# Transformer block: differential and sparse attention, gated merge, product-key expert layer

A Trainium2 kernel in Tile, and a series of changes to it. Each change is traced through the code, then its result is given.

A `Stream` object loads weight tiles over the sync queue into three `raw` slots, splits each but the `w1` tiles into high and low F32R parts, nearly all on ScalarE and VectorE, and hands nearly all of them to `step` in plan order. Each `step` takes one job, flushes postponed evacuations, spends credit on queued attention slots, splits ahead and then issues the projection matmuls into the four `acc` banks. Attention units run as a staged pipeline over the `lg`, `tp` and `pv` banks: a stage's `pre` reads what the stage before wrote, and its `post` writes the next banks. After the merge and output projections come layer norm, top-k key selection and the expert layer with `u` and `v`. Tracked dependencies and the slot counts of each tag order the engines.

## The inputs

The reference program's inputs, by name, type and shape:

~~~text
x: float32 [1, 256, 2048]
w_in: float32 [1, 2048, 9776]
da_lam_q: float32 [1, 2, 64]
da_lam_k: float32 [1, 2, 64]
da_subln_g: float32 [1, 128]
cmp_pe_k: float32 [1, 32, 64]
cmp_w1_k: float32 [1, 2048, 256]
cmp_w2_k: float32 [1, 256, 64]
cmp_pe_v: float32 [1, 32, 64]
cmp_w1_v: float32 [1, 2048, 256]
cmp_w2_v: float32 [1, 256, 64]
w_branch_da: float32 [1, 1024, 2048]
w_branch_nsa: float32 [1, 1024, 2048]
w_out: float32 [1, 2048, 2048]
ln1_g: float32 [1, 2048]
ln1_b: float32 [1, 2048]
peer_wq: float32 [1, 2048, 1024]
peer_subkey1: float32 [1, 128, 64]
peer_subkey2: float32 [1, 128, 64]
peer_u: float32 [1, 16384, 2048]
peer_v: float32 [1, 16384, 2048]
ln2_g: float32 [1, 2048]
ln2_b: float32 [1, 2048]
rel_bias: float32 [32, 24]
~~~

## The kernel

This version passes the check below. Parts that the changes do not touch are left out, as marked.

~~~python
import math
from contextlib import ExitStack
import numpy as np
import concourse.bass as bass
import concourse.tile as tile
from concourse import mybir
from concourse._compat import with_exitstack
F32 = mybir.dt.float32
F32R = mybir.dt.float32r
F16 = mybir.dt.float16
U32 = mybir.dt.uint32
I32 = mybir.dt.int32
AF = mybir.ActivationFunctionType
OP = mybir.AluOpType
AX = mybir.AxisListType
PSUM = bass.MemoryType.PSUM
DRAM = bass.MemoryType.DRAM
S = 256
D = 2048
KT = 16
HALF = 1024
ALPHA = 2.0 ** 0.25
EPS = 1e-5
BIG = 3.0e38
NEG = -1e30
NCB = 15
NCAND = 50
I2 = 128
GSCALE = 2.0 ** 14
GCOST = 1.2
WARM = 14
CHUNKS = (
    ("qd0", "T", 512), ("qd1", "T", 512), ("kd0", "T", 512), ("kd1", "T", 512),
    ("vd0", "N", 512), ("vd1", "N", 512), ("cc", "T", 512), ("kk", "T", 512),
# ... lines 35 to 38 left out
CAND_SEGS = ((0, 1, 16), (1, 1, 8), (2, 1, 5), (3, 1, 4), (4, 1, 3), (5, 3, 2), (8, 8, 1))
def dap(t, offset, ap):
    return bass.AP(tensor=t.tensor, offset=t.offset + offset, ap=ap)
class Stream:
    def __init__(self, nc, pool, nraw, nsplit):
        self.nc = nc
        self.pool = pool
        self.nraw = nraw
        self.nsplit = nsplit
        self.jobs = []
        self.raw = {}
        self.parts = {}
        self.loaded = 0
        self.split_to = 0
        self.pos = 0
        self.cap = None
        self.depth = 2
    def add(self, src, width, kind="split", dest=None, into=None):
        self.jobs.append((src, width, kind, dest, into))
    def load_to(self, n):
        while self.loaded < min(n, len(self.jobs)):
            src, width, _, _, t = self.jobs[self.loaded]
            if t is None:
                t = self.pool.tile([128, HALF], F32, name="raw", bufs=self.nraw)
            self.nc.sync.dma_start(t[:, :width], src)
            self.raw[self.loaded] = t
            self.loaded += 1
    def split_upto(self, n, sub=None):
        sub = sub or self.nc.vector
        while self.split_to < min(n, len(self.jobs), self.cap or n):
            i = self.split_to
            self.load_to(i + 1)
            _, width, kind, dest, _ = self.jobs[i]
            raw = self.raw.pop(i)
            if kind == "split":
                his, los = [], []
                nb = 1 if width <= 512 else 2
                w = width // nb
                for b in range(nb):
                    hi = self.pool.tile([128, 512], F32R, name="hi", bufs=self.nsplit)
                    lo = self.pool.tile([128, 512], F32R, name="lo", bufs=self.nsplit)
                    r = raw[:, b * w:b * w + w]
                    self.nc.scalar.copy(hi[:, :w], r)
                    sub.tensor_tensor(lo[:, :w], r, hi[:, :w].bitcast(F32), op=OP.subtract)
                    his.append(hi[:, :w])
                    los.append(lo[:, :w])
                self.parts[i] = (his, los)
            elif kind == "dest":
                hv, lv = dest()
                self.nc.scalar.copy(hv, raw[:, :width])
                sub.tensor_tensor(lv, raw[:, :width], hv.bitcast(F32), op=OP.subtract)
                self.parts[i] = None
            else:
                self.parts[i] = (raw,)
            self.split_to += 1
    def take(self):
        i = self.pos
        self.pos += 1
        self.split_upto(i + 1)
        return self.parts.pop(i)
    def ahead(self):
        self.split_upto(self.pos + self.depth)
        self.load_ahead()
    def load_ahead(self):
        n, free = self.split_to, self.nraw
        while n < len(self.jobs) and (free or self.jobs[n][4] is not None):
            free -= self.jobs[n][4] is None
            n += 1
        self.load_to(n)
@with_exitstack
def block_kernel(ctx, tc, x, xT, w_in, rel_bias, onehot, lamq, lamk, subln_g, pe, w1, w2k, w2v, cmask,
                 wbda, wbnsa, wout, ln1_gT, ln1_bT, ln1_g, ln1_b, wq, subk, u, v, ln2_g, ln2_b, out):
    nc = tc.nc
    V, A, PE, GP = nc.vector, nc.scalar, nc.tensor, nc.gpsimd
    ctx.enter_context(tc.manual_schedule())
    const = ctx.enter_context(tc.tile_pool(name="const", bufs=1))
    stream = ctx.enter_context(tc.tile_pool(name="stream", bufs=3))
    dram = ctx.enter_context(tc.tile_pool(name="dram", bufs=1, space=DRAM))
    psctx = ExitStack()
    ps = psctx.enter_context(tc.tile_pool(name="ps", bufs=1, space=PSUM))
    W = Stream(nc, stream, 3, 6)
    deferred = []
    late = []
    slots = []
    state = {"c": 0.0}
    def flush(every=False):
        for q in (deferred, late) if every else (deferred,):
            for f in q:
                f()
            q.clear()
    def step(fn, credit=1.0):
        part = W.take()
        flush()
        now, late[:] = list(late), []
        state["c"] = min(state["c"] + credit, 2.0)
        post = None
        while credit and slots and state["c"] > 0 and post is None:
            cost, pre, post = slots.pop(0)
            state["c"] -= cost
            if pre:
                pre()
        for f in now:
            f()
        W.ahead()
        fn(*(part or ()))
        if post:
            post()
    def drain():
        flush(True)
        while slots:
            _, pre, post = slots.pop(0)
            if pre:
                pre()
            if post:
                post()
            flush()
    def bg(cost, pre, post=None):
        slots.append((cost, pre, post))
    def bank(name, bufs):
        return ps.tile([128, 512], F32, name=name, bufs=bufs)
    def mm(o, a, b, start, stop):
        PE.matmul(o, a, b, start=start, stop=stop, skip_group_check=True)
    def mm_T(bk, his, los, mh, ml, k0, klast):
        for a, (h, l) in enumerate(zip(his, los)):
            k = k0 + a
            for cb in range(4):
# ... lines 165 to 168 left out
                mm(o, l[:, cs], mh[:, k, :], False, k == klast)
    def mm_N(bk, his, los, sh, sl, k0, tiles, kfirst=0, klast=15):
        for a, (h, l) in enumerate(zip(his, los)):
            k = k0 + a
            for t in tiles:
                ts = slice(128 * t, 128 * t + 128)
                mm(bk[t], sh[:, k, ts], h, k == kfirst, False)
                mm(bk[t], sh[:, k, ts], l, False, False)
                mm(bk[t], sl[:, k, ts], h, False, k == klast)
    def halves(pair):
        return [[t[:, 0:512], t[:, 512:1024]] for t in pair]
    def identity(pool):
        t = pool.tile([128, 128], F32, name="ident")
        GP.memset(t, 0.0)
        GP.affine_select(out=t, in_=t, compare_op=OP.not_equal, fill=1.0, base=0,
                         pattern=[[-1, 128]], channel_multiplier=1)
        return t
    eps = const.tile([128, 1], F32, name="eps")
    V.memset(eps, EPS)
    bias_d = dram.tile([24, 383], F32, name="bias_d")
    skew_d = dram.tile([24, 128, 383], F32, name="skew_d")
    h_d = dram.tile([128, 2, D], F32, name="h_d")
    act_d = dram.tile([I2 // 2, 128, 512], F32, name="act_d")
    pL = ExitStack()
    lp = pL.enter_context(tc.tile_pool(name="lp", bufs=1))
    ident = identity(lp)
    warm = bank("tp", 1)
    for _ in range(WARM):
        mm(warm[:, 0:128], ident, ident, True, True)
    pX = ExitStack()
    xp = pX.enter_context(tc.tile_pool(name="xp", bufs=1))
    pA = ExitStack()
    xhi = xp.tile([128, KT, S], F32R, name="xhi")
    xlo = xp.tile([128, KT, S], F32R, name="xlo")
    def x_job(k, n):
        W.add(dap(xT, k * S, [[KT * S, 128], [1, n * S]]), n * S, "dest",
              lambda: [t[:, k:k + n, :].rearrange("p a b -> p (a b)") for t in (xhi, xlo)],
              xraw[:, k * S:(k + n) * S])
        plan.append(("x", None, 0, 0, n // 4))
    xraw = lp.tile([128, KT * S], F32, name="gn")
    plan = []
    off = 0
    for name, form, width in CHUNKS:
        for j in range(8):
            if off == 0:
                x_job(0, 2)
                for b in range(2):
                    W.add(dap(w_in, 512 * b, [[1024, 128], [1, 512]]), 512)
                    plan.append((name, form, width, 0, b))
                x_job(2, 2)
            else:
                if name == "qd0" and j % 2 == 0:
                    x_job(2 * j, 4)
                W.add(dap(w_in, off, [[2 * width, 128], [1, 2 * width]]), 2 * width)
                plan.append((name, form, width, j, 0))
            off += 256 * width
            if name == "qn1":
                W.add(dap(w1, j * 128 * 1024, [[1024, 128], [1, 1024]]), 1024, "raw")
                plan.append(("w1", None, j // 4, j % 4, 0))
    for n in range(4):
        for br, wt in ((0, wbda), (1, wbnsa)):
            for j in range(4):
                W.add(dap(wt, (n * 4 + j) * 128 * 1024, [[1024, 128], [1, 1024]]), 1024)
    hold = {}
    for n in range(4):
        for j in range(8):
            W.add(dap(wout, (n * 8 + j) * 128 * 1024, [[1024, 128], [1, 1024]]), 1024,
                  *(("dest", lambda j=j: hold[j]) if n == 3 and j < 6 else ()))
    for n in range(2):
        for j in range(8):
            W.add(dap(wq, (n * 8 + j) * 128 * 1024, [[1024, 128], [1, 1024]]), 1024,
                  *(("dest", lambda: hold["q"]) if n == 0 and j == 3 else ()))
    for i2 in range(I2):
        for j in range(2):
            W.add(dap(u, (2 * i2 + j) * 128 * 1024, [[1024, 128], [1, 1024]]), 1024)
    W.load_ahead()
    ap_ = pA.enter_context(tc.tile_pool(name="attn", bufs=1))
    early = lp.tile([128, 4096], F32, name="gd")
    relb = ap_.tile([64, 24], F32, name="relb")
    oneh = early[0:64, 0:383]
    GP.memset(relb, NEG)
    GP.dma_start(relb[0:32, :], rel_bias)
    GP.dma_start(oneh, onehot)
    brow = early[0:24, 384:767]
    def bias_mm():
        bps = bank("lg", 2)
        PE.matmul(bps[0:24, 0:383], relb, oneh, start=True, stop=True)
        deferred.append(lambda: V.tensor_copy(brow, bps[0:24, 0:383]))
    def bias_skew(k):
        if k == 0:
            nc.sync.dma_start(bias_d, brow)
        else:
            nc.sync.dma_start(skew_d[6 * k - 6:6 * k],
                              dap(bias_d, 383 * 6 * (k - 1), [[383, 6], [0, 128], [1, 383]]))
# ... lines 263 to 268 left out
    def bcast(dst, src, n):
        GP.dma_start(dst, dap(src, 0, [[0, 128], [1, n]]))
    lq = early[:, 768:896]
    lk = early[:, 896:1024]
    gsub = ap_.tile([128, 128], F32, name="gsub")
# ... lines 274 to 276 left out
    cm = ap_.tile([128, 2, 2, NCB], F32, name="cm")
    GP.dma_start(cm, cmask)
    pet = ap_.tile([128, 2, 16], F32, name="pet")
    GP.dma_start(pet, pe)
    w2ks = ap_.tile([128, 2, 128], F32, name="w2ks")
    w2vs = ap_.tile([128, 2, 64], F32, name="w2vs")
# ... lines 283 to 285 left out
    nlam = ap_.tile([128, 1], F32, name="nlam")
    lsum = ap_.tile([128, 2], F32, name="lsum")
    lam_init = 0.8 - 0.6 * math.exp(0.0)
    def lam():
        V.tensor_tensor(lq, lq, lk, op=OP.mult)
        V.tensor_reduce(out=lsum, in_=lq.rearrange("p (a b) -> p a b", a=2), op=OP.add, axis=AX.X)
        A.activation(lsum, lsum, AF.Exp)
        V.tensor_tensor(nlam, lsum[:, 1:2], lsum[:, 0:1], op=OP.subtract)
        V.tensor_scalar(nlam, nlam, -lam_init, None, op0=OP.add)
    bg(1, lam)
    qdT = ap_.tile([128, 8, S], F32, name="qdT")
    kdT = ap_.tile([128, 8, S], F32, name="kdT")
    qs = [ap_.tile([128, 8, S], F32R, name=f"qs{i}") for i in range(2)]
    vd = ap_.tile([128, 2, 1024], F32, name="vd")
    khi = ap_.tile([128, 4, 2, S], F32R, name="khi")
    klo = ap_.tile([128, 4, 2, S], F32R, name="klo")
    vm = ap_.tile([128, 2, 560], F32, name="vm")
    cT = early[:, 1024:2048].rearrange("p (a s) -> p a s", a=4)
    AT = [early[:, 2048 + 1024 * i:2048 + 1024 * i + 960].rearrange("p (a g c) -> p a g c", a=16, g=4)
          for i in range(2)]
    gt = {}
    hidK = ap_.tile([128, 2, 4, NCB], F32, name="hidK")
    hidV = ap_.tile([128, 2, 4, 4, 32], F32, name="hidV")
    kcT = ap_.tile([128, 4, 2, 16], F32, name="kcT")
    vcb = ap_.tile([128, 4, 256], F32, name="vcb")
    on = lp.tile([128, 2, D], F32, name="r1")
# ... lines 312 to 314 left out
    gsig = ap_.tile([128, 2, 48], F32, name="gsig")
# ... lines 316 to 318 left out
    def evac_T(name, acc, *bs):
        for b in bs:
# ... lines 321 to 336 left out
            elif name[0] == "g":
                nm = "gd" if name[1] < "4" else "gn"
                if nm not in gt:
                    gt[nm] = lp.tile([128, KT, S], F32, name=nm)
                k = 4 * (int(name[1]) % 4) + 2 * b
                A.copy(gt[nm][:, k:k + 2, :], src)
            elif name == "kk":
                for o in range(2):
                    here, there = slice(64 * o, 64 * o + 64), slice(64 - 64 * o, 128 - 64 * o)
                    A.copy(khi[here, o::2, b, :], src[here])
                    V.tensor_tensor(klo[here, o::2, b, :], src[here], khi[here, o::2, b, :].bitcast(F32),
                                    op=OP.subtract)
                    for kt in (khi, klo):
                        GP.tensor_copy(kt[there, o::2, b, :], kt[here, o::2, b, :])
            else:
                A.copy(cT[:, 2 * b:2 * b + 2, :], src)
        if name == "cc" and 1 in bs:
            for i, (kv, g) in enumerate([(kv, g) for kv in range(2) for g in range(4)]):
                slots.insert(i, (0.6, lambda kv=kv, g=g: build_AT(kv, g), None))
    def evac_N(name, width, acc):
        for t in range(2):
            dst = vd if name[1] == "d" else vm
            k = int(name[2]) * width
            A.copy(dst[:, t, k:k + width], acc[t][:, :width])
        if name == "vm1":
            A.activation(gsig, vm[:, :, 512:560], AF.Exp, scale=-1.0)
            V.tensor_scalar(gsig, gsig, 1.0, None, op0=OP.add)
            V.reciprocal(gsig, gsig)
    def build_AT(kv, g):
        src = cT[64 * (g % 2):64 * (g % 2) + 64, 2 * kv + g // 2, :]
        for jj in range(2):
            s = bass.AP(tensor=src.tensor, offset=src.offset + jj, ap=[list(src.ap[0]), [2, 16], [16, NCB]])
            V.tensor_tensor(AT[kv][64 * jj:64 * jj + 64, :, g, :], s,
                            pet[64 * jj:64 * jj + 64, kv, :, None].to_broadcast([64, 16, NCB]), op=OP.add)
    tbs = {}
    def load_tb(h):
        if h < 24 and h not in tbs:
            t = ap_.tile([128, S], F32, name="tb", bufs=4)
            GP.dma_start(t, dap(skew_d, h * 128 * 383 + 127, [[382, 128], [1, S]]))
            tbs[h] = t
    units = [("da", h) for h in range(8)] + [(br, h) for h in range(16) for br in ("slc", "win")]
    ust = {}
    def u_logits(un):
        kind, h = un
        st = ust.setdefault(un, {})
        if kind == "da":
            load_tb(h)
            load_tb(h + 1)
# ... lines 385 to 405 left out
    def u_softmax(un):
# ... lines 407 to 411 left out
        nm = ap_.tile([128, 4], F32, name="nm", bufs=3)
        sm = ap_.tile([128, 4], F32, name="sm", bufs=6)
        st["P"] = []
        for m, lg in enumerate(st["lg"]):
            P = ap_.tile([128, 384], F32, name="P", bufs=4)
# ... lines 417 to 423 left out
        rs = ap_.tile([128, 4], F32, name="rs", bufs=6)
        V.reciprocal(rs[:, 0:2 * n], sm[:, 0:2 * n])
        if kind == "da":
            c = ap_.tile([128, 2], F32, name="cda", bufs=3)
# ... lines 428 to 441 left out
    def u_trans(un):
        st = ust[un]
        tp = bank("tp", 1)
        P = st["P"][0]
        for b in range(3):
            PE.transpose(tp[:, 128 * b:128 * b + 128], P[:, 128 * b:128 * b + 128], ident)
        st["tp"] = tp
    def u_evac(un):
        st = ust[un]
        wt = ap_.tile([128, 384], F32, name="wt", bufs=3)
        if un[1] % 2 == 0:
            A.copy(wt, st["tp"][:, 0:384])
        else:
            V.tensor_copy(wt, st["tp"][:, 0:384])
        st["wt"] = wt
    def u_pv(un):
        kind, h = un
        st = ust[un]
        if kind == "da":
            n, vv, c0 = 128, vd, h * 128
        else:
            n, vv, c0 = 64, vm, (0 if kind == "slc" else 256) + (h // 4) * 64
        pv = bank("pv", 1)
        wt = st["wt"]
        mm(pv[:, n:2 * n], wt[:, 0:128], vv[:, 0, c0:c0 + n], True, False)
        mm(pv[:, n:2 * n], wt[:, 128:256], vv[:, 1, c0:c0 + n], False, True)
        mm(pv[:, 0:n], wt[:, 256:384], vv[:, 0, c0:c0 + n], True, True)
        st["pv"] = pv
    def u_out(un):
        kind, h = un
        st = ust.pop(un)
        rs, pv = st["rs"], st["pv"]
        for t in range(2):
            r = rs[:, 1 - t:2 - t]
            if kind == "da":
                V.tensor_scalar(o_sb[:, t, h * 128:h * 128 + 128], pv[:, t * 128:t * 128 + 128], r, None, op0=OP.mult)
            else:
                d = n_sb[:, t, h * 64:h * 64 + 64]
                V.scalar_tensor_tensor(d, pv[:, t * 64:t * 64 + 64], r, d, op0=OP.mult, op1=OP.add)
    def pipeline(us, pace):
        n = len(us)
        for k in range(n + 5):
            def pre(k=k):
                if 0 <= k - 1 < n:
                    u_softmax(us[k - 1])
                if 0 <= k - 3 < n:
                    u_evac(us[k - 3])
                if 0 <= k - 5 < n:
                    u_out(us[k - 5])
            def post(k=k):
                if 0 <= k < n:
                    u_logits(us[k])
                if 0 <= k - 2 < n:
                    u_trans(us[k - 2])
                if 0 <= k - 4 < n:
                    u_pv(us[k - 4])
            if pace < 2:
                bg(pace, pre, post)
            else:
                bg(1, pre)
                bg(pace - 1, None, post)
    def da_finish():
        st = {}
        def squares(t):
            if t == 0:
                st["sq"] = ap_.tile([128, 2, 1024], F32, name="vd")
                st["ss"] = ap_.tile([128, 2, 8], F32, name="ss")
            sq = st["sq"][:, t, :]
            V.tensor_tensor(sq, o_sb[:, t, :], o_sb[:, t, :], op=OP.mult)
            V.tensor_reduce(out=st["ss"][:, t, :], in_=sq.rearrange("p (h e) -> p h e", h=8), op=OP.add, axis=AX.X)
        def rms():
            ss = st["ss"]
            A.activation(ss, ss, AF.Sqrt, scale=1.0 / 128.0, bias=eps)
            V.reciprocal(ss, ss)
            V.tensor_scalar(ss, ss, 1.0 - lam_init, None, op0=OP.mult)
        def scale(t):
            ov = o_sb[:, t, :].rearrange("p (h e) -> p h e", h=8)
            V.tensor_tensor(ov, ov, st["ss"][:, t, :, None].to_broadcast([128, 8, 128]), op=OP.mult)
            V.tensor_tensor(ov, ov, gsub[:, None, :].to_broadcast([128, 8, 128]), op=OP.mult)
        bg(2, lambda: squares(0))
        bg(2, lambda: squares(1))
        bg(1, rms)
        bg(2, lambda: scale(0))
        bg(2, lambda: scale(1))
    def to_T(src, hi, lo):
        def part(b):
            tp = bank("tp", 1)
            for a in range(2):
                for t in range(2):
                    PE.transpose(tp[:, 256 * a + 128 * t:256 * a + 128 * t + 128],
                                 src[:, t, (2 * b + a) * 128:(2 * b + a) * 128 + 128], ident)
            def ev():
                tv = tp.rearrange("p (a s) -> p a s", a=2)
                A.copy(hi[:, 2 * b:2 * b + 2, :], tv)
                V.tensor_tensor(lo[:, 2 * b:2 * b + 2, :], tv, hi[:, 2 * b:2 * b + 2, :].bitcast(F32),
                                op=OP.subtract)
            deferred.append(ev)
        return part
    hps = {}
    def w1_step(kv, j, raw):
        if j == 0:
            hps[kv] = bank("acc", 4)
        wv = raw.rearrange("p (a n) -> p a n", a=4)
        for a in range(4):
            jt = 4 * j + a
            for b in range(2):
                mm(hps[kv][:, 64 * b:64 * b + 60], wv[:, a, 128 * b:128 * b + 128],
                   AT[kv][:, jt, :, :], jt == 0 and b == 0, jt == 15)
        if j == 3:
            late.append(lambda: w1_evac(kv))
    def w1_evac(kv):
        src = hps[kv][:, 0:128].rearrange("p (b n) -> p b n", b=2)[:, :, 0:60]
        if kv == 0:
            A.activation(hidK, src.rearrange("p b (g c) -> p b g c", g=4), AF.Gelu_apprx_tanh)
        else:
            hv = ap_.tile([128, 2, 60], F32, name="hv")
            A.activation(hv, src, AF.Gelu_apprx_tanh)
            for b in range(2):
                V.tensor_copy(hidV[:, b, :, :, 0:NCB],
                              hv[:, b, :].rearrange("p (g c) -> p g c", g=4)[:, :, None, :]
                              .to_broadcast([128, 4, 4, NCB]))
    def cmp_kv():
        p = bank("tp", 1)
        for b in range(2):
            mm(p[:, 0:60], w2ks[:, b, :], hidK[:, b, :, :], b == 0, b == 1)
        for g in range(4):
            for b in range(2):
                mm(p[:, 64 + 64 * g:128 + 64 * g], hidV[:, b, g, :, :], w2vs[:, b, :], False, b == 1)
        def ev():
            for o in range(2):
                here = slice(64 * o, 64 * o + 64)
                V.tensor_copy(kcT[here, :, o, 0:NCB], p[here, 0:60].rearrange("p (g c) -> p g c", g=4))
            for r in range(4):
                V.tensor_copy(vcb[32 * r:32 * r + 32, :, 64 * r:64 * r + 64],
                              p[32 * r:32 * r + 32, 64:320].rearrange("p (g d) -> p g d", g=4))
        deferred.append(ev)
    cst = {}
    def cmp_logits():
        lg = bank("lg", 2)
        for t in range(2):
            for hp in range(8):
                mm(lg[:, t * 256 + hp * 32:t * 256 + hp * 32 + 32],
                   qnT[:, hp // 4, hp % 4, t * 128:t * 128 + 128], kcT[:, hp // 2, :, :], True, True)
        cst["lg"] = lg.rearrange("p (t h c) -> p t h c", t=2, h=16)
    def cmp_softmax():
        Pc = ap_.tile([128, 2, 16, 32], F32, name="hidV")
        GP.memset(Pc, 0.0)
        mx = ap_.tile([128, 2, 16], F32, name="cmx")
# ... lines 590 to 610 left out
    def cmp_trans(t):
        tp = bank("tp", 1)
        for b in range(4):
            PE.transpose(tp[:, 128 * b:128 * b + 128],
                         cst["P"][:, t, 4 * b:4 * b + 4, :].rearrange("p a b -> p (a b)"), ident)
        def ev():
            cw = ap_.tile([128, 512], F32, name="cw")
            A.copy(cw, tp)
            cst["w"] = cw
        deferred.append(ev)
    def cmp_pv(t, b):
        pv = bank("pv", 1)
        for a in range(2):
            g = 2 * b + a
            mm(pv[:, 256 * a:256 * a + 256], cst["w"][:, 128 * g:128 * g + 128], vcb[:, g, :], True, True)
        def ev():
            V.tensor_tensor(n_sb[:, t, 512 * b:512 * b + 512].rearrange("p (h d) -> p h d", h=8),
                            pv.rearrange("p (h d) -> p h d", h=8),
                            cst["r"][:, t, 8 * b:8 * b + 8, None].to_broadcast([128, 8, 64]), op=OP.mult)
        deferred.append(ev)
    parts = {}
    def parts_of(nm, tags):
        parts[nm] = [ap_.tile([128, 8, S], F32R, name=tag) for tag in tags]
    acc = {}
    for name, form, width, j, half in plan:
        if name == "x":
            step(lambda: None, half)
            continue
        if name == "w1":
            step(lambda raw, kv=width, jj=j: w1_step(kv, jj, raw), 0)
            continue
        if name == "cc" and j == 1:
            pipeline(units[:8], 2.9)
            da_finish()
            bg(1, lambda: parts_of("a", ("qdT", "kdT")))
            for b in range(4):
                bg(1, None, lambda b=b: to_T(o_sb, *parts["a"])(b))
        if name == "g0" and j == 0:
# ... lines 649 to 653 left out
                bg(1, None, lambda t=t: cmp_trans(t))
                for b in range(2):
                    bg(1, None, lambda t=t, b=b: cmp_pv(t, b))
            pipeline(units[8:], 1)
            bg(1, lambda: parts_of("n", ("qs0", "vd")))
            for b in range(4):
                bg(1, None, lambda b=b: to_T(n_sb, *parts["n"])(b))
        if form == "T":
            def fn(hi, lo, j=j, half=half):
                if j == 0 and half == 0:
                    acc["b"] = [bank("acc", 4) for _ in range(2)]
                mm_T(acc["b"], hi, lo, xhi, xlo, 2 * j + half, 15)
            step(fn, 0.5 if name == "qd0" and j == 0 else 1)
            if j == 7:
                def ev(name=name, b=acc["b"]):
                    evac_T(name, b, 0)
                    late.append(lambda: evac_T(name, b, 1))
                late.append(ev)
        else:
            def fn(hi, lo, j=j, width=width):
                if j == 0:
                    acc["b"] = [bank("acc", 4) for _ in range(2)]
                mm_N([b[:, :width] for b in acc["b"]], hi, lo, xhi, xlo, 2 * j, (0, 1))
# ... lines 677 to 679 left out
    mhi = xp.tile([128, KT, S], F32R, name="xhi")
    mlo = xp.tile([128, KT, S], F32R, name="xlo")
    def gates(nm, n, b):
        return gt[nm][:, 4 * n + 2 * b:4 * n + 2 * b + 2, :]
    def sigmoids(nm, n):
        g = gt[nm][:, 4 * n:4 * n + 4, :]
        A.activation(g, g, AF.Sigmoid)
    def merge_a(n, bk):
        sigmoids("gd", n)
        for b in range(2):
            gd = gates("gd", n, b)
            V.tensor_tensor(gd, bk[b].rearrange("p (a s) -> p a s", a=2), gd, op=OP.mult)
    def merge_b(n, bk, b):
        gd, gn = gates("gd", n, b), gates("gn", n, b)
        V.tensor_tensor(gn, bk[b].rearrange("p (a s) -> p a s", a=2), gn, op=OP.mult)
        V.tensor_tensor(gd, gd, gn, op=OP.add)
    def merge_parts(n, b):
        k = 4 * n + 2 * b
        gd = gates("gd", n, b)
        A.copy(mhi[:, k:k + 2, :], gd)
        V.tensor_tensor(mlo[:, k:k + 2, :], gd, mhi[:, k:k + 2, :].bitcast(F32), op=OP.subtract)
    def merge(n, bk):
        bg(1, lambda: [sigmoids("gn", n), merge_b(n, bk, 0)])
        bg(1, lambda: [merge_b(n, bk, 1), merge_parts(n, 0)])
        bg(1, lambda: merge_parts(n, 1))
    for n in range(4):
        for br in range(2):
            bk = [bank("acc", 4) for _ in range(2)]
            if n == 0 and br == 1:
                drain()
            shi, slo = parts["a" if br == 0 else "n"]
            for j in range(4):
                def fn(hi, lo, j=j):
                    mm_T(bk, hi, lo, shi, slo, 2 * j, 7)
                step(fn)
            if br == 0:
                bg(1, lambda n=n, bk=bk: merge_a(n, bk))
# ... lines 717 to 720 left out
    r1 = lp.tile([128, 2, D], F32, name="r1")
    xt = lp.tile([128, 2, D], F32, name="gd")
# ... lines 723 to 726 left out
    st1 = const.tile([128, 2, 4, 6], F32, name="st")
    pH = ExitStack()
    hp = pH.enter_context(tc.tile_pool(name="hold", bufs=1))
    for j in range(2, 6):
        hold[j] = [hp.tile([128, HALF], F32R, name=f"h{x}{j}") for x in "hl"]
    hgn = lp.tile([128, 4, HALF], F32R, name="gn")
# ... lines 733 to 735 left out
    g1T = const.tile([128, KT], F32, name="g1T")
    b1T = const.tile([128, KT], F32, name="b1T")
    GP.dma_start(g1T, ln1_gT)
    GP.dma_start(b1T, ln1_bT)
    def residual(r, st, h, bk, t, n):
        d = r[:, t, n * 512:n * 512 + 512]
        V.scalar_tensor_tensor(d, h[:, t, n * 512:n * 512 + 512], ALPHA, bk, op0=OP.mult, op1=OP.add)
        V.bn_stats(out=st[:, t, n, :], in_=d)
    W.cap = W.pos + 33
    for n in range(4):
        bk = [bank("acc", 4) for _ in range(2)]
        def out_mm(j, hi, lo, ts_, bk=bk, **flags):
            mm_N(bk, hi, lo, mhi, mlo, 2 * j, ts_, **flags)
        for j in range(8):
            def fn(*parts, j=j):
                if n == 3:
                    hold[j] = parts or halves(hold[j])
                out_mm(j, *(parts or hold[j]), (0, 1) if n < 3 else (0,))
# ... lines 754 to 758 left out
    def stats(st, t):
        mv = const.tile([128, 2], F32, name="mv", bufs=2)
        rstd = const.tile([128, 1], F32, name="rstd", bufs=2)
        V.bn_aggr(out=mv, in_=st[:, t, :, :].rearrange("p a b -> p (a b)"))
        A.activation(rstd, mv[:, 1:2], AF.Sqrt, bias=eps)
        V.reciprocal(rstd, rstd)
        return mv, rstd
    def norm(t):
        residual(r1, st1, xt, bk[t], t, 3)
        mv, rstd = stats(st1, t)
        for n in range(4):
            d = r1[:, t, n * 512:n * 512 + 512]
            V.tensor_scalar(d, d, mv[:, 0:1], rstd, op0=OP.subtract, op1=OP.mult)
    norm(0)
    pY = ExitStack()
    yp = pY.enter_context(tc.tile_pool(name="yp", bufs=1, side="right"))
    yhi = yp.tile([128, KT, S], F32R, name="yhi")
    ylo = yp.tile([128, KT, S], F32R, name="ylo")
# ... lines 777 to 784 left out
    def y_parts(t, tps, sub_eng):
        def sub(c, yt):
            h, l = [y[:, 4 * c:4 * c + 4, 128 * t:128 * t + 128] for y in (yhi, ylo)]
            sub_eng.tensor_tensor(l, yt, h.bitcast(F32), op=OP.subtract)
        last = None
        for c, tp in enumerate(tps):
            yt = hp.tile([128, 4, 128], F32, name="yt", bufs=2)
# ... lines 792 to 803 left out
    def out_1(js):
        for j in js:
            out_mm(j, *hold[j], (1,), kfirst=12, klast=11)
# ... lines 807 to 825 left out
    slotT = yp.tile([128, 4, S], F16, name="slotT")
    tk = pT.enter_context(tc.tile_pool(name="tk", bufs=1, side="right"))
    gb = lp.tile([128, 2, D], F32, name="gd")
    def rows_of(dst, src, q):
        c = slice(HALF * q, HALF * q + HALF)
        GP.dma_start(dst[:, c], dap(src, HALF * q, [[0, 128], [1, HALF]]))
# ... lines 832 to 836 left out
    iota = tk.tile([128, 64], F32, name="iota")
    GP.iota(iota, pattern=[[1, 64]], base=0, channel_multiplier=0, allow_small_or_imprecise_dtypes=True)
    sk = tk.tile([128, 256], F32, name="sk")
# ... lines 840 to 842 left out
    sc = tk.tile([128, 2, 8, 256], F32, name="sc")
    vv = tk.tile([128, 2, 8, 2, 16], F32, name="vv")
    ix = tk.tile([128, 2, 8, 2, 16], U32, name="ix")
    ixf = tk.tile([128, 2, 8, 2, 16], F32, name="ixf")
    cand = tk.tile([128, 2, 8, NCAND], F32, name="cand")
    cid = tk.tile([128, 2, 8, NCAND], F32, name="cid")
    best = tk.tile([128, 2, 8, 16], F32, name="best")
    pos = tk.tile([128, 2, 8, 16], U32, name="pos")
    posf = tk.tile([128, 2, 8, 16], F32, name="posf")
    eid = tk.tile([128, 2, 8, 16], F32, name="eid")
    eidi = tk.tile([128, 2, 8, 16], I32, name="eidi")
    sel = tk.tile([128, 3, 2, 128], F32, name="sel")
    gsum = tk.tile([128, 2, 8], F32, name="gsum")
    qrow = tk.tile([128, 2, 512], F32, name="qrow")
# ... lines 857 to 865 left out
    def q_rows():
        qts[0] = tk.tile([128, 4, S], F32, name="qt", bufs=2)
        for t in range(2):
            A.copy(qrow[:, t, :], bkq[t])
    def q_trans(t):
        tp = bank("tp", 1)
        for a in range(4):
            PE.transpose(tp[:, 128 * a:128 * a + 128], qrow[:, t, 128 * a:128 * a + 128], ident_k)
        deferred.append(lambda: A.copy(qts[0][:, :, 128 * t:128 * t + 128], tp.rearrange("p (a s) -> p a s", a=4)))
    def q_evac(bk):
        qts[1] = tk.tile([128, 4, S], F32, name="qt", bufs=2)
        for b in range(2):
            A.copy(qts[1][:, 2 * b:2 * b + 2, :], bk[b].rearrange("p (a s) -> p a s", a=2))
    def scores(h):
        lg = bank("lg", 2)
        for t in range(2):
            mm(lg[:, 256 * t:256 * t + 256], qts[h // 4][:, h % 4, 128 * t:128 * t + 128], sk, True, True)
        deferred.append(lambda: A.copy(sc[:, :, h, :], lg.rearrange("p (t n) -> p t n", t=2)))
    def top16(items):
# ... lines 885 to 887 left out
        for src, o, i in items:
            V.max_index(out=i[:, 0:8], in_max=o[:, 0:8], in_values=src)
            w = tk.tile([128, 128], F32, name="wk", bufs=4)[:, 0:src.shape[-1]]
# ... lines 891 to 896 left out
    def key_top(h, t):
        top16([(sc[:, t, h, 128 * b:128 * b + 128], vv[:, t, h, b, :], ix[:, t, h, b, :]) for b in range(2)])
# ... lines 899 to 915 left out
    def cand_top(t, h):
        top16([(cand[:, t, k, :], best[:, t, k, :], pos[:, t, k, :]) for k in (h, h + 1)])
    eqs = {}
    def pick(t, h):
        if h == 0:
            V.tensor_copy(posf[:, t], pos[:, t])
        eq = tk.tile([128, 16, NCAND], F32, name="eq", bufs=2)
# ... lines 923 to 944 left out
    def sel_T(t):
        tp = bank("tp", 1)
        for c in range(3):
            PE.transpose(tp[:, 128 * c:128 * c + 128], sel[:, c, t, :], ident_k)
        def ev():
            ts = slice(128 * t, 128 * t + 128)
            A.copy(slotT[:, 0:2, ts], tp[:, 0:256].rearrange("p (c s) -> p c s", c=2))
            A.activation(slotT[:, 2, ts], tp[:, 256:384], AF.Copy, scale=GSCALE)
            V.scalar_tensor_tensor(slotT[:, 3, ts], tp[:, 256:384], GSCALE, slotT[:, 2, ts],
                                   op0=OP.mult, op1=OP.subtract)
        deferred.append(ev)
# ... lines 956 to 958 left out
    HI = I2 // 2
    NP = I2 // 2
    def open_G(i):
# ... lines 962 to 964 left out
        else:
            pT.close()
            gs["oh"] = pO.enter_context(tc.tile_pool(name="ohp", bufs=1, side="right"))
            gs["n0"] = len(stashed)
            keys = gs["keys"] = gs["oh"].tile([128, 128], F16, name="keys")
            GP.iota(keys, pattern=[[1, 128]], base=0, channel_multiplier=0, allow_small_or_imprecise_dtypes=True)
        gp = pG[i].enter_context(tc.tile_pool(name=f"gp{i}", bufs=1))
        gs["G", i] = gp.tile([128, HI, S], F32, name=f"G{i}")
# ... lines 973 to 998 left out
    def G_pair(p):
        q = p % (NP // 2)
        return gs["G", p // (NP // 2)][:, 2 * q:2 * q + 2, :].rearrange("p a s -> p (a s)")
    def g_onehot(q):
        oa = gs["oh"].tile([128, 4, 128], F16, name="oa", bufs=2)
        eq = gs["oh"].tile([128, 4, 128], F16, name="eq", bufs=1)
        ob = gs["oh"].tile([128, 2, 4, 128], F16, name="ob", bufs=2)
# ... lines 1006 to 1012 left out
    def g_mm(q):
        gps = bank("lg", 2)
        oa, ob = gs.pop(q)
        for k in range(4):
            for c in range(2):
                mm(gps[:, 128 * k:128 * k + 128], oa[:, k, :], ob[:, c, k, :], k == 0 and c == 0, c == 1)
        def ev():
            gv = gps.rearrange("p (t i) -> p i t", t=4)
            ts = slice(4 * q, 4 * q + 4)
            n0 = min(2 * gs["n0"], HI)
            g0, g1 = gs["G", 0], gs["G", 1]
            V.scalar_tensor_tensor(g0[:, 0:n0, ts], gv[:, 0:n0, :], 1.0 / GSCALE, g0[:, 0:n0, ts],
                                   op0=OP.mult, op1=OP.mult)
            if n0 < HI:
                A.activation(g0[:, n0:HI, ts], gv[:, n0:HI, :], AF.Copy, scale=1.0 / GSCALE)
            A.activation(g1[:, :, ts], gv[:, HI:I2, :], AF.Copy, scale=1.0 / GSCALE)
            if q == 63:
                gs["done"] = True
                pO.close()
# ... lines 1032 to 1036 left out
    for p in range(NP):
        bk = bank("acc", 4)
        for b in range(2):
            for j in range(2):
                def fn(hi, lo, b=b, j=j):
                    o = bk[:, 256 * b:256 * b + 256]
                    for a in range(8):
                        k = 8 * j + a
                        h, l = [x[a // 4][:, 128 * (a % 4):128 * (a % 4) + 128] for x in (hi, lo)]
                        mm(o, h, yhi[:, k, :], k == 0 and b == 0, False)
                        mm(o, h, ylo[:, k, :], False, False)
                        mm(o, l, yhi[:, k, :], False, k == 15)
                step(fn)
        def ev(p=p, bk=bk):
            if ("G", 1) not in gs and p < NP // 2:
                A.activation(G_pair(p), bk, AF.Gelu_apprx_tanh)
                stashed.append(p)
                return
            act = yp.tile([128, 512], F32, name="act", bufs=1)
            A.activation(act, bk, AF.Gelu_apprx_tanh)
            if gs["done"]:
                V.tensor_tensor(G_pair(p), act, G_pair(p), op=OP.mult)
            else:
                A.dma_start(act_d[p], act)
                spilled.append(p)
# ... lines 1062 to 1072 left out
    w0 = pG[2].enter_context(tc.tile_pool(name="w0", bufs=1))
    back = {}
    wsp = {}
    def reload(n):
        if n < NP and vorder[n] in spilled:
            t = wp.tile([128, 512], F32, name="back", bufs=3)
            GP.dma_start(t, act_d[vorder[n]])
            back[n] = t
    def wsplit(n):
# ... lines 1082 to 1087 left out
        whi = pool.tile([128, 512], F32R, name="whi", bufs=bufs)
        wlo = pool.tile([128, 512], F32R, name="wlo", bufs=bufs)
# ... lines 1090 to 1097 left out
    vps = ctx.enter_context(tc.tile_pool(name="vps", bufs=1, space=PSUM, reuse_waits="tile"))
    wp = ctx.enter_context(tc.tile_pool(name="wp", bufs=1, side="right"))
    acc = [[vps.tile([128, 512], F32, name=f"o{t}{c}") for c in range(4)] for t in range(2)]
    second_half = [n for n in range(NP) if vorder[n] >= NP // 2]
    st2 = const.tile([128, 2, 4, 6], F32, name="st")
    fin = {}
    def open_tail():
        pG[1].close()
        fp = ctx.enter_context(tc.tile_pool(name="fp", bufs=1))
        fin["h"] = fp.tile([128, 2, D], F32, name="hb")
        fin["g"] = fp.tile([128, 2, D], F32, name="g2")
# ... lines 1109 to 1115 left out
        for n, b in held[:3]:
            for j in range(2):
                last_hold[n, b, j] = [fp.tile([128, HALF], F32R, name=f"v{x}{n}{b}{j}") for x in "hl"]
    pieces = []
    def v_mm(n, b, j, hi, lo, ts_, cs=(0, 1)):
        whi, wlo = wsp[n]
        first = n == 0 and b == 0
# ... lines 1123 to 1130 left out
    for n in range(NP):
# ... lines 1132 to 1142 left out
                def fn(*parts):
                    if (n, b) in held:
                        parts = last_hold[n, b, j] = parts or halves(last_hold[n, b, j])
                    v_mm(n, b, j, *parts, (0,) if (n, b) in held else (0, 1))
# ... lines 1147 to 1150 left out
        if n == NP - 12:
            A.activation(const.tile([128, 1], F32, name="rstd", bufs=2), eps, AF.Sqrt)
# ... lines 1153 to 1156 left out
    def chunk(t, n):
        return h2[:, t, n * 512:n * 512 + 512], slice(n * 512, n * 512 + 512)
    def store(t, n):
        d, c = chunk(t, n)
        nc.sync.dma_start(out[t, :, c], d)
    def by_pool(t, n, mv, rstd):
        if n == 0:
            nmr = fin["n", t] = const.tile([128, 1], F32, name="nmr", bufs=2)
# ... lines 1165 to 1170 left out
    def by_dve(t, n, mv, rstd):
        d, c = chunk(t, n)
        V.scalar_tensor_tensor(d, d, mv[:, 0:1], g2[:, 0, c], op0=OP.subtract, op1=OP.mult)
        V.scalar_tensor_tensor(d, d, rstd, g2[:, 1, c], op0=OP.mult, op1=OP.add)
        store(t, n)
# ... lines 1176 to 1189 left out
_SHAPE = (1, 256, 2048)
def _tiles(w, width):
    w = np.asarray(w)
    K, N = w.shape
    return w.reshape(K // 256, 2, 128, N // width, width).transpose(3, 0, 2, 1, 4).reshape(-1)
# ... lines 1195 to 1204 left out
def _cmask():
    q = np.arange(256).reshape(2, 128)
    ok = (np.arange(NCB)[None, None, :] * 16 + 31) <= q[:, :, None]
    m = np.stack([np.where(ok, 0.0, NEG), ok.astype(np.float64)], axis=2)
    return np.ascontiguousarray(m.transpose(1, 0, 2, 3)).astype(np.float32)
# ... lines 1210 to 1251 left out
_ARGS = ["x", "xT", "w_in", "rel_bias", "onehot", "lamq", "lamk", "subln_g", "pe", "w1", "w2k", "w2v", "cmask",
         "wbda", "wbnsa", "wout", "ln1_gT", "ln1_bT", "ln1_g", "ln1_b", "wq", "subk", "u", "v", "ln2_g", "ln2_b"]
def kernel(**inputs):
# ... lines 1255 to 1259 left out
    for name in _ARGS:
        a = np.ascontiguousarray(laid[name])
        arrays[f"in_{name}_dram"] = a
        args.append(nc.dram_tensor(f"in_{name}_dram", a.shape, mybir.dt.from_np(a.dtype), kind="ExternalInput").ap())
    args.append(nc.dram_tensor("out_0_dram", (2, 128, D), F32, kind="ExternalOutput").ap())
# ... lines 1265 to 1269 left out
~~~

## The check

Each version is built for the chip and then run in the instruction-level simulator with its race detector on. The run must end, and the outputs must be finite and agree with the reference within bounds. A version can fail by a data race (a PSUM bank conflict among them), a semaphore race, a deadlock, NaN or inf, wrong values, a read of memory that it has not written, or a refusal by the build. The simulator fills memory that was never written with NaN and refuses most reads of bytes that still belong to an earlier tile. Tile gives a tile its slot at its first write; tiles of one tag take their slots in the order in which the code first writes them, while other ready work may be reordered; a deadlock over slots is found when the kernel is built.

## Change 1, to the kernel above

~~~diff
--- before.py
+++ after.py
@@ -28,7 +28,7 @@
 I2 = 128
 GSCALE = 2.0 ** 14
 GCOST = 1.2
-WARM = 14
+WARM = 12
 CHUNKS = (
     ("qd0", "T", 512), ("qd1", "T", 512), ("kd0", "T", 512), ("kd1", "T", 512),
     ("vd0", "N", 512), ("vd1", "N", 512), ("cc", "T", 512), ("kk", "T", 512),
@@ -53,13 +53,12 @@
         self.pos = 0
         self.cap = None
         self.depth = 2
-    def add(self, src, width, kind="split", dest=None, into=None):
-        self.jobs.append((src, width, kind, dest, into))
+    def add(self, src, width, kind="split", dest=None):
+        self.jobs.append((src, width, kind, dest))
     def load_to(self, n):
         while self.loaded < min(n, len(self.jobs)):
-            src, width, _, _, t = self.jobs[self.loaded]
-            if t is None:
-                t = self.pool.tile([128, HALF], F32, name="raw", bufs=self.nraw)
+            src, width, _, _ = self.jobs[self.loaded]
+            t = self.pool.tile([128, HALF], F32, name="raw", bufs=self.nraw)
             self.nc.sync.dma_start(t[:, :width], src)
             self.raw[self.loaded] = t
             self.loaded += 1
@@ -68,7 +67,7 @@
         while self.split_to < min(n, len(self.jobs), self.cap or n):
             i = self.split_to
             self.load_to(i + 1)
-            _, width, kind, dest, _ = self.jobs[i]
+            _, width, kind, dest = self.jobs[i]
             raw = self.raw.pop(i)
             if kind == "split":
                 his, los = [], []
@@ -98,13 +97,7 @@
         return self.parts.pop(i)
     def ahead(self):
         self.split_upto(self.pos + self.depth)
-        self.load_ahead()
-    def load_ahead(self):
-        n, free = self.split_to, self.nraw
-        while n < len(self.jobs) and (free or self.jobs[n][4] is not None):
-            free -= self.jobs[n][4] is None
-            n += 1
-        self.load_to(n)
+        self.load_to(self.split_to + self.nraw)
 @with_exitstack
 def block_kernel(ctx, tc, x, xT, w_in, rel_bias, onehot, lamq, lamk, subln_g, pe, w1, w2k, w2v, cmask,
                  wbda, wbnsa, wout, ln1_gT, ln1_bT, ln1_g, ln1_b, wq, subk, u, v, ln2_g, ln2_b, out):
@@ -202,10 +195,8 @@
     xlo = xp.tile([128, KT, S], F32R, name="xlo")
     def x_job(k, n):
         W.add(dap(xT, k * S, [[KT * S, 128], [1, n * S]]), n * S, "dest",
-              lambda: [t[:, k:k + n, :].rearrange("p a b -> p (a b)") for t in (xhi, xlo)],
-              xraw[:, k * S:(k + n) * S])
+              lambda: [t[:, k:k + n, :].rearrange("p a b -> p (a b)") for t in (xhi, xlo)])
         plan.append(("x", None, 0, 0, n // 4))
-    xraw = lp.tile([128, KT * S], F32, name="gn")
     plan = []
     off = 0
     for name, form, width in CHUNKS:
@@ -241,7 +232,7 @@
     for i2 in range(I2):
         for j in range(2):
             W.add(dap(u, (2 * i2 + j) * 128 * 1024, [[1024, 128], [1, 1024]]), 1024)
-    W.load_ahead()
+    W.load_to(3)
     ap_ = pA.enter_context(tc.tile_pool(name="attn", bufs=1))
     early = lp.tile([128, 4096], F32, name="gd")
     relb = ap_.tile([64, 24], F32, name="relb")
@@ -495,11 +486,7 @@
                     u_trans(us[k - 2])
                 if 0 <= k - 4 < n:
                     u_pv(us[k - 4])
-            if pace < 2:
-                bg(pace, pre, post)
-            else:
-                bg(1, pre)
-                bg(pace - 1, None, post)
+            bg(pace, pre, post)
     def da_finish():
         st = {}
         def squares(t):
~~~

The change loads the x pieces into rotating `raw` tiles instead of `xraw`, replaces `load_ahead` with `load_to` counts, lowers `WARM` to 12 and queues each `pipeline` stage as one slot. Two things are to be checked: whether every `raw` tile is read by its split before its slot is loaded again, and whether the slots that fill `parts["a"]` run before the merge matmuls use it.

`W = Stream(nc, stream, 3, 6)` gives the tag `raw` three slots, and `self.load_to(self.split_to + self.nraw)` loads at most three jobs past `split_to`. For an x piece, kind `"dest"`, the copy into `hv` and the subtraction into `lv` both read `raw` before `self.split_to += 1`. Its width is 512 or 1024, and the tile has 1024 columns. Only `w1` tiles count as split before `w1_step` reads them. A load that needs such a slot waits for those matmuls, which use no later job. Every tile is read before its slot is refilled.

From cc, j = 1, the queue receives 13 slots of 2.9 (37.7), 9 from `da_finish`, 1 for `parts_of` and 4 for `to_T`. Eight `build_AT` slots of 0.6 go in front, making 56.5. Slots leave in order, each stage's `pre` reads the banks of the stage before ahead of its own `post`, and each step of the cc, kk and g chunks adds 1. cc gives 7 and kk 8. `gates` reads four n from both `gd` and `gn`, so eight g chunks give 64. The 79 credits cover 56.5 with 22.5 over, so `parts["a"]` is complete when `shi, slo` is taken.

Verdict: it passes the check.

Result: the version passed the check.

## Change 2, to the kernel above

~~~diff
--- before.py
+++ after.py
@@ -223,7 +223,7 @@
                 plan.append((name, form, width, j, 0))
             off += 256 * width
             if name == "qn1":
-                W.add(dap(w1, j * 128 * 1024, [[1024, 128], [1, 1024]]), 1024, "raw")
+                W.add(dap(w1, j * 128 * 1024, [[1024, 128], [1, 1024]]), 1024)
                 plan.append(("w1", None, j // 4, j % 4, 0))
     for n in range(4):
         for br, wt in ((0, wbda), (1, wbnsa)):
@@ -303,6 +303,7 @@
     cT = early[:, 1024:2048].rearrange("p (a s) -> p a s", a=4)
     AT = [early[:, 2048 + 1024 * i:2048 + 1024 * i + 960].rearrange("p (a g c) -> p a g c", a=16, g=4)
           for i in range(2)]
+    AThi, ATlo = [], []
     gt = {}
     hidK = ap_.tile([128, 2, 4, NCB], F32, name="hidK")
     hidV = ap_.tile([128, 2, 4, 4, 32], F32, name="hidV")
@@ -353,6 +354,8 @@
         if name == "cc" and 1 in bs:
             for i, (kv, g) in enumerate([(kv, g) for kv in range(2) for g in range(4)]):
                 slots.insert(i, (0.6, lambda kv=kv, g=g: build_AT(kv, g), None))
+            for kv in range(2):
+                slots.insert(8 + kv, (1.0, lambda kv=kv: split_AT(kv), None))
     def evac_N(name, width, acc):
         for t in range(2):
             dst = vd if name[1] == "d" else vm
@@ -368,6 +371,14 @@
             s = bass.AP(tensor=src.tensor, offset=src.offset + jj, ap=[list(src.ap[0]), [2, 16], [16, NCB]])
             V.tensor_tensor(AT[kv][64 * jj:64 * jj + 64, :, g, :], s,
                             pet[64 * jj:64 * jj + 64, kv, :, None].to_broadcast([64, 16, NCB]), op=OP.add)
+    def split_AT(kv):
+        if kv == 0:
+            t = lp.tile([128, 4096], F32R, name="gn")
+            views = [t[:, 960 * i:960 * i + 960].rearrange("p (a g c) -> p a g c", a=16, g=4) for i in range(4)]
+            AThi.extend(views[0:2])
+            ATlo.extend(views[2:4])
+        A.copy(AThi[kv], AT[kv])
+        GP.tensor_tensor(ATlo[kv], AT[kv], AThi[kv].bitcast(F32), op=OP.subtract)
     tbs = {}
     def load_tb(h):
         if h < 24 and h not in tbs:
@@ -538,28 +549,39 @@
             deferred.append(ev)
         return part
     hps = {}
-    def w1_step(kv, j, raw):
+    def w1_step(kv, j, his, los):
         if j == 0:
             hps[kv] = bank("acc", 4)
-        wv = raw.rearrange("p (a n) -> p a n", a=4)
+        o = hps[kv][0:60, 0:256]
         for a in range(4):
             jt = 4 * j + a
+            h, l = [w[a // 2][:, 256 * (a % 2):256 * (a % 2) + 256] for w in (his, los)]
+            ah, al = [t[:, jt, :, :] for t in (AThi[kv], ATlo[kv])]
+            mm(o, ah, h, jt == 0, False)
+            mm(o, ah, l, False, False)
+            mm(o, al, h, False, jt == 15)
+        if j == 3 and kv == 1:
+            late.append(w1_evac)
+    def w1_evac():
+        hid = early[0:60, 1024:1536].rearrange("p (k n) -> p k n", k=2)
+        for kv in range(2):
+            A.copy(hid[:, kv, :], hps[kv][0:60, 0:256])
+        slots.insert(0, (1, None, lambda: w1_trans(hid)))
+    def w1_trans(hid):
+        tp = bank("acc", 4)
+        for kv in range(2):
             for b in range(2):
-                mm(hps[kv][:, 64 * b:64 * b + 60], wv[:, a, 128 * b:128 * b + 128],
-                   AT[kv][:, jt, :, :], jt == 0 and b == 0, jt == 15)
-        if j == 3:
-            late.append(lambda: w1_evac(kv))
-    def w1_evac(kv):
-        src = hps[kv][:, 0:128].rearrange("p (b n) -> p b n", b=2)[:, :, 0:60]
-        if kv == 0:
-            A.activation(hidK, src.rearrange("p b (g c) -> p b g c", g=4), AF.Gelu_apprx_tanh)
-        else:
+                PE.transpose(tp[:, 120 * kv + 60 * b:120 * kv + 60 * b + 60], hid[:, kv, 128 * b:128 * b + 128],
+                             ident[0:60, 0:60])
+        def ev():
+            A.activation(hidK, tp[:, 0:120].rearrange("p (b g c) -> p b g c", b=2, g=4), AF.Gelu_apprx_tanh)
             hv = ap_.tile([128, 2, 60], F32, name="hv")
-            A.activation(hv, src, AF.Gelu_apprx_tanh)
+            A.activation(hv, tp[:, 120:240].rearrange("p (b n) -> p b n", b=2), AF.Gelu_apprx_tanh)
             for b in range(2):
                 V.tensor_copy(hidV[:, b, :, :, 0:NCB],
                               hv[:, b, :].rearrange("p (g c) -> p g c", g=4)[:, :, None, :]
                               .to_broadcast([128, 4, 4, NCB]))
+        deferred.append(ev)
     def cmp_kv():
         p = bank("tp", 1)
         for b in range(2):
@@ -637,10 +659,10 @@
             step(lambda: None, half)
             continue
         if name == "w1":
-            step(lambda raw, kv=width, jj=j: w1_step(kv, jj, raw), 0)
+            step(lambda hi, lo, kv=width, jj=j: w1_step(kv, jj, hi, lo), 0)
             continue
         if name == "cc" and j == 1:
-            pipeline(units[:8], 2.9)
+            pipeline(units[:8], 2.65)
             da_finish()
             bg(1, lambda: parts_of("a", ("qdT", "kdT")))
             for b in range(4):
~~~

The change splits the `w1` weights and `AT` into high and low parts, makes `AT` the stationary operand, transposes the result through an `acc` bank and sets the pace to 2.65. Two things are to be checked: whether the four `acc` slots are always evacuated before `w1_trans` and later chunks write them, and whether `hidK` and `hidV` are written before `cmp_kv` reads them.

At j = 0 qn1 takes two `acc` banks. `hps[0]` and `hps[1]` take the other two, after the chunk before has been evacuated through `late`. After qn1's j = 7 its `ev` reads bank 0 in the last `w1` step. The following step's `now` list holds the read of bank 1 and then `w1_evac`, both ahead of `fn`, where the next chunk takes its pair. `w1_evac` copies both `hps` banks, so `w1_trans` writes a bank already read. Its `ev` is flushed one step later. No slot then queued costs more than 2 and each vm0 step adds 280/512, so `w1_trans` leaves the queue within four credited steps, inside the chunk's eight. Four slots suffice. `split_AT(1)` stands behind 5.8 of work at the front from kk's j = 1 step on and the credit exceeds -2 there, so it is popped within eight credited steps, inside kk's last six and the other qn chunk's eight, before qn1's first `w1_step`.

The compression stages join the end of `slots` at g0, j = 0, while `w1_trans` is inserted at index 0. From cc, j = 1, the work ahead of them is 34.45 + 4.8 + 2 + 14 = 55.25. Credit is capped at 2 there. The rest of cc, kk, two qn and two vm chunks add 38.75, and g0's first step makes 41.75. The queue has not reached `cmp_kv`, so `w1_trans` and its `ev` write `hidK` and `hidV` first.

Verdict: it passes the check.

Result: the version passed the check.

## Change 3, to the kernel above

~~~diff
--- before.py
+++ after.py
@@ -495,11 +495,7 @@
                     u_trans(us[k - 2])
                 if 0 <= k - 4 < n:
                     u_pv(us[k - 4])
-            if pace < 2:
-                bg(pace, pre, post)
-            else:
-                bg(1, pre)
-                bg(pace - 1, None, post)
+            bg(pace, pre, post)
     def da_finish():
         st = {}
         def squares(t):
~~~

The change makes `pipeline` queue `pre` and `post` of each stage as one slot at every pace. Two things are to be checked: whether each `tp`, `lg` and `pv` bank is read before the next stage writes its slot, and whether the slots that fill `parts["a"]` have run before the merge matmuls read it.

Stage k's `post` writes `lg` for unit k, `tp` for unit k-2 and `pv` for unit k-4. Stage k+1's `pre` calls `u_softmax(us[k])`, `u_evac(us[k-2])` and `u_out(us[k-4])`, which read exactly those three. In `step` a popped slot runs `pre()` before `W.ahead()` and `fn`, and `post()` after them. The loop also stops at the first slot with a post. The only slots put in front of the stages are `build_AT`, which works in SBUF alone. So the single `tp` and `pv` banks and the `lg` banks are read before they are written again.

The 13 stages cost 13 x 2.9 = 37.7, `da_finish` 9, `parts_of` 1, the four `to_T` slots 4 and the eight `build_AT` slots 4.8, in all 56.5. They leave in order, at one credit per step in the cc, kk and g chunks. cc from j = 1 gives 7 steps and kk 8. The merge reads four groups from each of `gd` and `gn`, so eight g chunks give 64. With 79 credits, all four `to_T` parts and their deferred evacuations come before the merge takes `parts["a"]`.

Verdict: it passes the check.

Result: the version passed the check.

## Change 4, on top of change 3

~~~diff
--- before.py
+++ after.py
@@ -223,7 +223,7 @@
                 plan.append((name, form, width, j, 0))
             off += 256 * width
             if name == "qn1":
-                W.add(dap(w1, j * 128 * 1024, [[1024, 128], [1, 1024]]), 1024, "raw")
+                W.add(dap(w1, j * 128 * 1024, [[1024, 128], [1, 1024]]), 1024)
                 plan.append(("w1", None, j // 4, j % 4, 0))
     for n in range(4):
         for br, wt in ((0, wbda), (1, wbnsa)):
@@ -303,6 +303,8 @@
     cT = early[:, 1024:2048].rearrange("p (a s) -> p a s", a=4)
     AT = [early[:, 2048 + 1024 * i:2048 + 1024 * i + 960].rearrange("p (a g c) -> p a g c", a=16, g=4)
           for i in range(2)]
+    AThi = []
+    ATlo = [t.bitcast(F32R) for t in AT]
     gt = {}
     hidK = ap_.tile([128, 2, 4, NCB], F32, name="hidK")
     hidV = ap_.tile([128, 2, 4, 4, 32], F32, name="hidV")
@@ -353,6 +355,8 @@
         if name == "cc" and 1 in bs:
             for i, (kv, g) in enumerate([(kv, g) for kv in range(2) for g in range(4)]):
                 slots.insert(i, (0.6, lambda kv=kv, g=g: build_AT(kv, g), None))
+            for kv in range(2):
+                slots.insert(8 + kv, (1.0, lambda kv=kv: split_AT(kv), None))
     def evac_N(name, width, acc):
         for t in range(2):
             dst = vd if name[1] == "d" else vm
@@ -368,6 +372,12 @@
             s = bass.AP(tensor=src.tensor, offset=src.offset + jj, ap=[list(src.ap[0]), [2, 16], [16, NCB]])
             V.tensor_tensor(AT[kv][64 * jj:64 * jj + 64, :, g, :], s,
                             pet[64 * jj:64 * jj + 64, kv, :, None].to_broadcast([64, 16, NCB]), op=OP.add)
+    def split_AT(kv):
+        if kv == 0:
+            t = lp.tile([128, 4096], F32R, name="gn")
+            AThi.extend(t[:, 960 * i:960 * i + 960].rearrange("p (a g c) -> p a g c", a=16, g=4) for i in range(2))
+        A.copy(AThi[kv], AT[kv])
+        GP.tensor_tensor(ATlo[kv], AT[kv], AThi[kv].bitcast(F32), op=OP.subtract)
     tbs = {}
     def load_tb(h):
         if h < 24 and h not in tbs:
@@ -534,28 +544,39 @@
             deferred.append(ev)
         return part
     hps = {}
-    def w1_step(kv, j, raw):
+    def w1_step(kv, j, his, los):
         if j == 0:
             hps[kv] = bank("acc", 4)
-        wv = raw.rearrange("p (a n) -> p a n", a=4)
+        o = hps[kv][0:60, 0:256]
         for a in range(4):
             jt = 4 * j + a
-            for b in range(2):
-                mm(hps[kv][:, 64 * b:64 * b + 60], wv[:, a, 128 * b:128 * b + 128],
-                   AT[kv][:, jt, :, :], jt == 0 and b == 0, jt == 15)
+            h, l = [w[a // 2][:, 256 * (a % 2):256 * (a % 2) + 256] for w in (his, los)]
+            ah, al = [t[:, jt, :, :] for t in (AThi[kv], ATlo[kv])]
+            mm(o, ah, h, jt == 0, False)
+            mm(o, ah, l, False, False)
+            mm(o, al, h, False, jt == 15)
         if j == 3:
             late.append(lambda: w1_evac(kv))
     def w1_evac(kv):
-        src = hps[kv][:, 0:128].rearrange("p (b n) -> p b n", b=2)[:, :, 0:60]
-        if kv == 0:
-            A.activation(hidK, src.rearrange("p b (g c) -> p b g c", g=4), AF.Gelu_apprx_tanh)
-        else:
+        hid = early[0:60, 1024 + 256 * kv:1280 + 256 * kv]
+        A.copy(hid, hps[kv][0:60, 0:256])
+        slots.insert(0, (1, None, lambda: w1_trans(kv, hid)))
+    def w1_trans(kv, hid):
+        tp = bank("tp", 1)
+        for b in range(2):
+            PE.transpose(tp[:, 60 * b:60 * b + 60], hid[:, 128 * b:128 * b + 128], ident[0:60, 0:60])
+        src = tp[:, 0:120].rearrange("p (b n) -> p b n", b=2)
+        def ev():
+            if kv == 0:
+                A.activation(hidK, src.rearrange("p b (g c) -> p b g c", g=4), AF.Gelu_apprx_tanh)
+                return
             hv = ap_.tile([128, 2, 60], F32, name="hv")
             A.activation(hv, src, AF.Gelu_apprx_tanh)
             for b in range(2):
                 V.tensor_copy(hidV[:, b, :, :, 0:NCB],
                               hv[:, b, :].rearrange("p (g c) -> p g c", g=4)[:, :, None, :]
                               .to_broadcast([128, 4, 4, NCB]))
+        deferred.append(ev)
     def cmp_kv():
         p = bank("tp", 1)
         for b in range(2):
@@ -633,7 +654,7 @@
             step(lambda: None, half)
             continue
         if name == "w1":
-            step(lambda raw, kv=width, jj=j: w1_step(kv, jj, raw), 0)
+            step(lambda hi, lo, kv=width, jj=j: w1_step(kv, jj, hi, lo), 0)
             continue
         if name == "cc" and j == 1:
             pipeline(units[:8], 2.9)
~~~

The change splits the `w1` weights and `AT` into high and low parts, with `ATlo` over `AT`, and transposes each result through a `tp` bank from a slot inserted at the front. Two things are to be checked: whether `hidK` and `hidV` are written before `cmp_kv` reads them, and whether any earlier `tp` tile has been read by `u_evac` before `w1_trans` writes the bank.

`w1_trans` enters at index 0 of `slots`, and the compression stages join the end at g0, so in code order `hidK` and `hidV` are written before `cmp_kv` reads them.

`tp` has one slot. A stage's `post` writes it in `u_trans`, and the next stage's `pre` reads it in `u_evac`. From cc, j = 1, the 13 stages cost 37.7 and the inserted AT slots 6.8. cc, kk, one qn chunk and qn1 to j = 5 give 7 + 8 + 8 + 6 = 29 credits, so seven or eight stages have run and `u_trans` is still at work. The front insertion puts `w1_trans(0)` between a stage's `u_trans` and the `u_evac` of that tile.

Its `PE.transpose` waits for the slot, which is freed by `u_evac`. The following `w1` step has credit 0 and pops nothing. Its flush puts the Gelu that reads the new bank on ScalarE, and `W.ahead()` puts a split copy behind it and a VectorE subtraction that needs the copy. `u_evac` comes after these on either engine, and `tc.manual_schedule()` keeps each engine's written order. The Gelu waits for the transposes, so nothing can move.

Verdict: it deadlocks.

Result: the version deadlocked.

~~~text
DeadlockException: Deadlock detected!
Tile tp_3101 (needed by I-3102, InstMatmult from kernel.py::567) is waiting for a slot of tag 'tp' (without tag= or offset=, a tile's tag is its name) of pool 'ps' (bufs=1); all of that tag's slots are held by tp_2979.
Tile raw_3113 (needed by I-3114, InstDMACopy from kernel.py::63) is waiting for a slot of tag 'raw' (without tag= or offset=, a tile's tag is its name) of pool 'stream' (bufs=3); all of that tag's slots are held by raw_3018, raw_3052, raw_3075.
If the tiles on a line above must be live at the same time, raise bufs= for their tag or give some of them another tag.
  line 1282, in kernel: with tile.TileContext(nc) as tc:
~~~

## Change 5, on top of change 2

~~~diff
--- before.py
+++ after.py
@@ -506,11 +506,7 @@
                     u_trans(us[k - 2])
                 if 0 <= k - 4 < n:
                     u_pv(us[k - 4])
-            if pace < 2:
-                bg(pace, pre, post)
-            else:
-                bg(1, pre)
-                bg(pace - 1, None, post)
+            bg(pace, pre, post)
     def da_finish():
         st = {}
         def squares(t):
~~~

The change makes `pipeline` queue `pre` and `post` of each stage as one slot, with the da pace kept at 2.65. Two things are to be checked: whether `split_AT` has filled `AThi` and `ATlo` before `w1_step` reads them, and whether the slot inserted for `w1_trans` runs before `cmp_kv` and before the `gd` tile replaces `early`.

`evac_T` for cc inserts eight `build_AT` slots of 0.6 and then two `split_AT` slots of 1.0 at the front, in kk's j = 1 step. A slot is popped only while `state["c"]` is above 0 and none then queued costs more than 2.65, so the credit then exceeds -2.65. `split_AT(1)` is reached once 2.65 + 4.8 + 1.0 = 8.45 is covered, in nine credited steps. kk has six left, and the qn chunk that fills the other half of `qnT` has eight, so `AThi` and `ATlo` are filled before qn1's first `w1_step`.

`w1_evac` runs in the step after the last `w1` step and puts `w1_trans` at index 0. With credit above -2.65 and 280/512 added by each vm0 step, it is popped by the fifth credited step. `hid` lies in `early`, whose slot passes to `gt["gd"]` only when g0 is evacuated after its j = 7. The compression stages queued at g0 stand behind 34.45 + 4.8 + 2 + 14 = 55.25. By g0's first step at most 41.75 credits plus 2.65 overdrawn are spent, so `w1_trans` overtakes `cmp_kv`.

Verdict: it passes the check.

Result: the version passed the check.

## Change 6, on top of change 1

~~~diff
--- before.py
+++ after.py
@@ -486,7 +486,11 @@
                     u_trans(us[k - 2])
                 if 0 <= k - 4 < n:
                     u_pv(us[k - 4])
-            bg(pace, pre, post)
+            if pace < 2:
+                bg(pace, pre, post)
+            else:
+                bg(1, pre)
+                bg(pace - 1, None, post)
     def da_finish():
         st = {}
         def squares(t):
~~~

The change makes `pipeline` queue `pre` and `post` as two slots when the pace is 2 or more, and as one slot otherwise. Two things are to be checked: whether each `tp`, `lg` and `pv` bank is read before its slot is written again when other slots fall between the halves, and whether `parts["a"]` is filled before the merge matmuls read it.

For pace 2.9 the list now holds `bg(1, pre)` and then `bg(pace - 1, None, post)` for each k, popped from index 0 in that order. A `post` ends the step's loop, so stage k+1's `pre` follows stage k's `post` in a later step. That `pre` reads what the `post` wrote: `lg` of unit k in `u_softmax`, `tp` of unit k-2 in `u_evac`, `pv` of unit k-4 in `u_out`. Stage k+1's `post` writes the banks only after it. What can fall between the halves are projection steps, which use `acc`, and the inserted `build_AT` slots, which use SBUF. At pace 1 one slot still runs `pre` before `post`. Each bank is read first.

The halves cost 1 + 1.9, so 13 stages still cost 37.7. With `da_finish` at 9, `parts_of` at 1, `to_T` at 4 and `build_AT` at 4.8 the queue is 56.5. cc from j = 1 gives 7 credits, kk 8, and the eight g chunks that `gates` needs give 64. That is 79, so `parts["a"]` is written before the merge loop takes it.

Verdict: it passes the check.

Result: the version passed the check.
